# A change to a kernel

A Trainium2 kernel in raw Bass. Each change is traced through the code before it is run; then its result is given, and at the end why.

## The inputs

From the reference program:

~~~python
D_MODEL = 1024
BATCH = 1
SEQ = 256
DEPTH = 2
CHUNK = 64
MIX_WIDTH = D_MODEL
RWKV_HEADS = 8
RWKV_HEAD_DIM = 64
RWKV_WIDTH = RWKV_HEADS * RWKV_HEAD_DIM
DECAY_LORA = 64
ICL_LORA = 64
GATE_LORA = 128
RWKV_IN = 3 * RWKV_WIDTH + DECAY_LORA + ICL_LORA + GATE_LORA
RET_HEADS = 4
RET_QK_DIM = 64
RET_V_DIM = 128
RET_QK_WIDTH = RET_HEADS * RET_QK_DIM
RET_V_WIDTH = RET_HEADS * RET_V_DIM
RET_IN = 2 * RET_QK_WIDTH + 2 * RET_V_WIDTH
PROJ_WIDTH = RWKV_IN + RET_IN
D_FF = 2816
ROPE_BASE = 10000.0
NORM_EPS = 1e-6
LN_X_EPS = 64e-5
HEAD_DIM = 64
A_Q_HEADS = 8
A_KV_HEADS = 2
A_GROUP = A_Q_HEADS // A_KV_HEADS
WINDOW = 128
BLOCK = 128
ROPE_THETA = 500000.0
ROPE_DIM = HEAD_DIM // 4
A_WIDTH = A_Q_HEADS * HEAD_DIM
KV_WIDTH = A_KV_HEADS * HEAD_DIM
B_GROUPS = 8
B_GROUP_DIM = 64
B_WIDTH = B_GROUPS * B_GROUP_DIM
CHUNK_2 = 128
EVEN_IN_WIDTH = A_WIDTH + 2 * KV_WIDTH + 2 * B_WIDTH
EVEN_MIX_WIDTH = A_WIDTH + B_WIDTH
POOL_WINDOWS = (2, 4, 8, 16)
MEM_LEN = 256
def setup_inputs(seed=0):
    out = dict(first_inputs(seed))
    for name, value in second_inputs(seed + 1).items():
        if name != "x":
            out[name + "_2"] = value
    return out
def setup_inputs(seed=0):
    import zlib
    import numpy as np
    out = dict(_drawn_inputs(seed))
    spreads = {}
    factors = {'ln_x_b': 2.745,
     'l0_sinks_2': 8.0,
     'l0_sgu_ln_g_2': 2.97,
     'l0_sgu_ln_b_2': 8.0,
     'l1_ln3_b_2': 2.861}
    for name, (base, spread) in spreads.items():
        noise = np.random.default_rng([zlib.crc32(name.encode()), seed]).standard_normal(out[name].shape)
        drawn = base * np.exp(spread * noise) if base else spread * noise
        out[name] = __import__('jax').numpy.asarray(drawn.astype(out[name].dtype))
    for name, factor in factors.items():
        out[name] = (out[name] * factor).astype(out[name].dtype)
    return out
~~~

## The kernel

This version passes the check below. Parts that the changes do not touch are left out, as marked.

~~~python
from contextlib import ExitStack
import numpy as np
import concourse.bass as bass
from concourse import mybir
F32 = mybir.dt.float32
F32R = mybir.dt.float32r
BF16 = mybir.dt.bfloat16
I32 = mybir.dt.int32
ALU = mybir.AluOpType
ACT = mybir.ActivationFunctionType
AX = mybir.AxisListType
ds = bass.ds
P = 128
D = 1024
S = 256
# ... lines 16 to 21 left out
RW = RH * RN
# ... lines 23 to 29 left out
RETH = 4
DECAY = -float(np.exp(-0.5))
GW = 416
STEPS_FFN = FF // P
TURNS_FFN = STEPS_FFN // 2
T_IDENT, T_CUMI, T_CUMX, T_TOT, T_LMASK, T_LEV, T_ROT, T_DIST = 0, 128, 256, 384, 392, 904, 1672, 1800
T_RES = T_DIST
T_DW = 384
T2 = T_DIST + RETH * T_DW
T_SWA, T_TRI, T_INV, T_LT = 0, 384, 512, 520
T2_SMALL = 536
T_POOL = T2 + T2_SMALL
# ... lines 42 to 46 left out
W0 = 448
# ... lines 48 to 67 left out
PAIR_CHUNKS = 12
PC = PAIR_CHUNKS * NP
NSLOT = 3
# ... lines 71 to 77 left out
def tables():
# ... lines 79 to 97 left out
    for h in range(RETH):
        lg = np.log(1.0 - 2.0 ** (-5.0 - h))
        for c0, js, qs in ((0, np.arange(P), np.arange(S)), (S, np.arange(P) + P, np.arange(P) + P)):
            w = np.exp(lg * np.abs(qs[None, :] - js[:, None])) * (js[:, None] // CHUNK <= qs[None, :] // CHUNK) / 8.0
            t[:, T_DIST + h * T_DW + c0:T_DIST + h * T_DW + c0 + len(qs)] = w
    q = np.arange(P)[:, None]
    t[:, T2:T2 + P] = np.where(i <= q, 0.0, -1e30)
    t[:, T2 + P:T2 + 2 * P] = np.where(i > q, 0.0, -1e30)
    t[:, T2 + 2 * P:T2 + 3 * P] = np.where(i <= q, 0.0, -1e30)
    t[:, T2 + T_TRI:T2 + T_TRI + P] = j <= i
    t[:, T2 + T_INV:T2 + T_INV + 8] = (np.float32(500000.0) ** (-(np.arange(8, dtype=np.float32) * 2.0 / 16))).astype(np.float32)
    t[:, T2 + T_LT:T2 + T_LT + 16] = [b < a for a in range(4) for b in range(4)]
    to = np.arange(S)[None, :]
    for g, win in enumerate(POOLS):
        for n in range(NT):
            js = np.arange(P)[:, None] + n * P
            c0 = T_POOL + (g * NT + n) * S
            t[:, c0:c0 + S] = ((js <= to) & (js > to - win)) / np.minimum(to + 1, win) - (js == to)
    r = t[:, T3:]
    r[:, R_IOTA:R_IOTA + P] = i
    r[:, R_BEFORE:R_BEFORE + P] = j < i
    r[:, R_ONE:R_ONE + P] = 1
    r[:, R_KEY:R_KEY + NE] = NE - 1 - np.arange(NE)
    r[:, R_ID:R_ID + NE] = np.arange(NE)
    r[:, R_RANK:R_RANK + NE * NE] = np.arange(NE * NE) // NE
    return t.astype(np.float32)
VEC_LAYER = 63
RSQ = 7
# ... lines 126 to 132 stand in the diff
NORMS = 3 * DEPTH + 1
MASKS = ((0, 0), (1, 0), (0, 1), (1, 1)) + tuple((lev, hf) for lev in range(2, 6) for hf in range(2))
SHIFTS = 5
LAST_TURN = 20
def both_blocks(nc, A, out):
    ctx = ExitStack()
    with ctx:
        def sb(name, shape, dt=F32):
            return ctx.enter_context(nc.sbuf_tensor(name, shape, dt))
        def sem(name):
            return ctx.enter_context(nc.semaphore(name))
        PS = ctx.enter_context(nc.psum_tensor("PS", [P, 8, 512], F32))
        tab = sb("tab", [P, T_RES])
        x = sb("x", [P, NT, D])
        xn_at = nc.sbuf_base
        xn = sb("xn", [P, NT, D])
        xT_at = nc.sbuf_base
        xTh = sb("xTh", [P, KB, S], F32R)
        xTl = sb("xTl", [P, KB, S], F32R)
# ... lines 152 to 156 left out
        whi = sb("whi", [P, 3, 1024], F32R)
# ... lines 158 to 175 left out
        par = sb("par", [P, 5, RW])
        RA_at = nc.sbuf_base
        RA = sb("RA", [P, 5376])
        RB_at = nc.sbuf_base
        RB = sb("RB", [P, 5888])
# ... lines 181 to 195 left out
        ring = [at(f"ring{n}", [P, 1024], F32, offset=o) for n, o in enumerate((
# ... lines 197 to 211 left out
        ident = tab[:, T_IDENT:T_IDENT + P]
        acc = PS[:, 0:4, :].rearrange("p b n -> p (b n)")
        prev = RA[:, 0:3584].rearrange("p (t n) -> p t n", t=NT)
        mu = RA[:, 3584:5376]
# ... lines 216 to 223 left out
        WL = RB[:, 0:512]
        GL = RB[:, 512:1024]
# ... lines 226 to 228 left out
        dist = RB[:, 1536:3072].rearrange("p (h n) -> p h n", h=RETH)
# ... lines 230 to 249 left out
        pf = par[:].rearrange("p a n -> p (a n)")
# ... lines 251 to 275 left out
        rt_tab = tab[:, P:P + T3_WIDTH]
        hTp = tab[:, 1024:1536]
        iota, before, ones = (rt_tab[:, c0:c0 + P] for c0 in (R_IOTA, R_BEFORE, R_ONE))
# ... lines 279 to 319 left out
        used = [sem(f"{m}_used") for m in ("gate", "up", "down")]
# ... lines 321 to 330 left out
        chunk_hi = sem("chunk_hi")
        chunk_lo = sem("chunk_lo")
        chunk_used = sem("chunk_used")
# ... lines 334 to 337 left out
        param_in = sem("param_in")
# ... lines 339 to 454 left out
            def step(ins):
                step.n += 1
                ins.then_inc(signal, 1)
                eng.wait_ge(signal, start + step.n)
            step.n = 0
            return step
        def shift_cols(n):
            return slice(ORDER[n] * GW, min((ORDER[n] + 1) * GW, RWKV_IN))
        block = ctx.enter_context(nc.Block())
        @block.sync
        def _(sp):
            sp.dma_start(ident, A["tables"][:, T_IDENT:T_IDENT + P]).then_inc(start_in, 16)
            sp.dma_start(x[:], A["x"][0].rearrange("(t p) d -> p t d", p=P)).then_inc(start_in, 16)
            def chunk_load(q, n4, src, free=chunk_lo):
                hold(sp, free, 4 * n4 + q % 4 + 1)
                sp.dma_start(chunk_raw(q, src.shape[1], src.shape[2]), src).then_inc(chunk_in[q % 4], 16)
            def step_load(m, turn, j, src):
                hold(sp, lo_done[m], 2 * turn + j + 1)
                dst = raw[:, m, j]
# ... lines 474 to 480 stand in the diff
                        if chunks is not None:
                            hold(sp, chunk_lo, chunks - 3 + j + 4)
                        step_load(0, t0 + g, j, wg[l].rearrange("(k p) f -> p k f", p=P)[:, :, cols])
                        if chunks is not None:
                            hold(sp, chunk_lo, chunks - 1 + j + 4)
                        step_load(1, t0 + g, j, wu[l].rearrange("(k p) f -> p k f", p=P)[:, :, cols])
# ... lines 487 to 493 stand in the diff
                    hold(sp, lo_done[m], steps + CR)
            def chunks_multiplied(chunks):
# ... lines 496 to 511 stand in the diff
                    for c in range(4):
                        chunk_load(c, 10 * l + n, w_in[:, 2 * c:2 * c + 2, cols])
                w_out = A["w_out"][l].rearrange("(k p) n -> p k n", p=P)
                def out_load(i):
                    j, c = OUT_CHUNKS[i]
                    chunk_load(i % 4, 10 * l + 8 + i // 4, w_out[:, 2 * c:2 * c + 2, j * 512:(j + 1) * 512])
                for i in range(4):
                    out_load(i)
                hold(sp, tilde, l + 1)
                sp.dma_start(par[:, 0], A["ln_x_w"][l].partition_broadcast(P)).then_inc(ln_in, 16)
                sp.dma_start(par[:, 1], A["ln_x_b"][l].partition_broadcast(P)).then_inc(ln_in, 16)
                for i in range(4, 8):
                    out_load(i)
                ffn_load(A["ffn2_w_gate"], A["ffn2_w_up"], A["ffn2_w_down"], l, 2 * TURNS_FFN * l + TURNS_FFN, 40 * l + 40)
            sp.dma_start(gain[:, 0], A["final_norm"].partition_broadcast(P)).then_inc(gain_in[0], 16)
            def by_row(w):
                return w.rearrange("(k p) n -> p k n", p=P)
            q = 40 * DEPTH
            unsplit = 0
            last_split = True
            def load2(w, c0, width, split=True):
                nonlocal q, unsplit, last_split
                for c in range(4):
                    if last_split:
                        chunk_load(q, (q - unsplit) // 4, by_row(w)[:, 2 * c:2 * c + 2, c0:c0 + width])
                    else:
                        chunk_load(q, q // 4, by_row(w)[:, 2 * c:2 * c + 2, c0:c0 + width], chunk_used)
                    q += 1
                if not split:
                    unsplit += 4
                last_split = split
            steps_split(4 * STEPS_FFN)
            load2(A["l0_w_in_2"], 0, W0)
            sp.dma_start(mem, A["mem_2"][0].rearrange("(t p) d -> p t d", p=P)).then_inc(pool_in, 16)
            for l in range(DEPTH):
                w = {n: A[f"l{l}_{n}_2"] for n in ("w_in", "w_out", "xq", "xkv", "xo", "e_gate", "e_up", "e_down")}
                if l == 0:
                    for j in range(1, 4):
                        load2(w["w_in"], j * W0, W0)
                    for dst, src in (
                        (pf[:, 0:T2_SMALL], A["tables"][:, T2:T2 + T2_SMALL]),
                        (sinks, A["l0_sinks_2"].partition_broadcast(P)),
                        (rbias, A["router_bias_2"].partition_broadcast(P)),
                        (pscale, A["l1_pool_scale_2"].rearrange("(k p) -> p k", p=P)),
                        (sgb, A["l0_sgu_b_2"].rearrange("g t -> t g")),
                        (rw, by_row(A["router_w_2"])),
                        (sgu_g, A["l0_sgu_ln_g_2"].partition_broadcast(P)),
                        (sgu_bb, A["l0_sgu_ln_b_2"].partition_broadcast(P)),
                        (pos_i, A["positions_2"][0].rearrange("(t p) -> p t", p=P)),
                        (sgw, A["l0_sgu_w_2"].rearrange("g t s -> t g s")),
                        (rt_tab, A["tables"][:, T3:T_ALL]),
                    ):
                        sp.dma_start(dst, src, allow_slow_non_contiguous=True).then_inc(par2_in, 16)
                    for j in range(4):
                        load2(w["xkv"], j * 512, 512, split=False)
                else:
# ... lines 568 to 570 left out
                    sp.dma_start(pool_t.rearrange("p g t n -> p (g t n)"), A["tables"][:, T_POOL:T3]).then_inc(pool_in, 16)
                    for g in range(4):
                        chunk_load(q, (q - unsplit) // 4, A["l1_pool_w_2"][g].rearrange("(c p) d -> p c d", p=P))
# ... lines 574 to 577 left out
                if l == 0:
                    for j in range(4):
                        load2(A["l1_xkv_2"], j * 512, 512)
                chunks_multiplied(q)
                t0 = 4 * TURNS_FFN + ND * TURNS_E * l
# ... lines 583 to 601 left out
                def pair_load(c):
                    p, part, slot = c // PAIR_CHUNKS, c % PAIR_CHUNKS, c % NSLOT
# ... lines 604 to 608 left out
                    elif c:
                        hold(sp, gat_psum, UNITS * (l + 1))
                    for e in range(2):
                        dst = ring[2 * slot + e][:]
                        if part < 8:
                            sp.dma_start(dst.rearrange("p (k f) -> p k f", k=2), half_of("e_up" if part < 4 else "e_gate", at_p[e], part % 4)).then_inc(p_in[slot], 16)
                        else:
                            sp.dma_start(dst, rows_of(at_p[e], part - 8)).then_inc(p_in[slot], 16)
                n = 0
                at_l = [None, None]
                def large_load():
# ... lines 620 to 622 left out
                    elif n < NC - 4:
# ... lines 624 to 666 left out
        def _(pool):
# ... lines 668 to 671 left out
            with pool.Fori(0, DEPTH) as l:
# ... lines 673 to 676 left out
                for t in range(NT):
                    for lev, hf in MASKS:
# ... lines 679 to 685 left out
                        mask = tab[:, T_LEV + lev * P:T_LEV + (lev + 1) * P]
# ... lines 687 to 693 left out
            with pool.Fori(0, 3 * DEPTH) as k:
# ... lines 695 to 697 left out
        def _(act):
# ... lines 699 to 701 left out
                    nc.scalar.activation(dst[:, 2 * b:2 * b + 2, :], PS[:, 4 + b, :], ACT.Copy).then_inc(xT_act, 2)
            def turn_split(r):
                for b in range(4):
                    act.wait_ge(xT_psum, 4 * r + b + 1)
                    nc.scalar.activation(xTh[:, 2 * b:2 * b + 2, :].rearrange("p k s -> p (k s)"), PS[:, 4 + b, :], ACT.Copy).then_inc(xT_act, 1)
            def turn_scaled(r, gains, banks=range(4), at=4):
                for b in banks:
                    act.wait_ge(xT_psum, 4 * r + b + 1)
                    for i in range(2):
                        k = 2 * b + i
                        last = nc.scalar.activation(xTh[:, k, :], PS[:, at + b, i * S:(i + 1) * S], ACT.Copy, scale=gains[:, k:k + 1])
                    last.then_inc(xT_act, 1)
            def squares():
                for t in range(NT):
                    nc.scalar.activation(xn[:, t], x[:, t], ACT.Square, scale=1.0 / 32, accum_out=rs_in[:, t:t + 1]).then_inc(sq_done, 1)
            def split(m, turn, j, slot=None, past=0):
                act.wait_ge(raw_in[m][j], 16 * (turn + past) + 16)
                if slot is None:
                    act.wait_ge(used[m], 2 * turn + j + 1)
# ... lines 721 to 727 stand in the diff
                act.wait_ge(chunk_in[c], 16 * n4 + 16)
                act.wait_ge(chunk_used, 4 * n4 + c + (3 if c % 2 else 1))
                nc.scalar.activation(whi[:, SPLIT_AT[c], 0:2 * width], raw[:, c // 2, c % 2, 0:2 * width], ACT.Copy).then_inc(chunk_hi, 1)
            def step(turn, j, more=True, ffn=False):
# ... lines 732 to 742 stand in the diff
                        step(t0 + g, j, ffn=True)
                step(t0 + TURNS_FFN - 1, 0, ffn=True)
                step(t0 + TURNS_FFN - 1, 1, False, ffn=True)
            def experts(l):
                t0 = 4 * TURNS_FFN + ND * TURNS_E * l
                t_end = t0 + ND * TURNS_E
                n = 0
                def split_e():
                    nonlocal n
                    act.wait_ge(e_raw_in(n), 16 * (t_end + NC // NRAW * l + n // NRAW + 1))
                    if n < 3:
                        act.wait_ge(used[n], 2 * t_end + 1)
                    elif n < NW:
                        act.wait_ge(p_used, PC * (l + 1))
                    else:
                        act.wait_ge(e_used, NC * l + n - NW + 1)
                    nc.scalar.activation(e_w(n)[0], e_raw(n), ACT.Copy).then_inc(e_hi, 1)
                    n += 1
                def silu_e(i):
# ... lines 762 to 774 left out
                for p in range(NP):
                    for s in range(3):
# ... lines 777 to 783 left out
                        if u + 1 < STEPS_D:
                            split(0, turn + j, 1 - j, past=past)
# ... lines 786 to 790 left out
                        if u + 1 < STEPS_D:
                            split(1, turn + j, 1 - j, past=past)
                        else:
                            split_e()
                        act.wait_ge(used[1], 2 * turn + j + 1 + 1)
                        nc.scalar.activation(gs[:, j], PS[:, 4 + j, 0:S], ACT.Silu).then_inc(silu_ready, 1)
                        split(2, turn, j, past=past)
                pair_out(NP - 1)
                for i in range(NL + 1):
                    if i < NL:
                        if i:
# ... lines 802 to 810 left out
                            else:
                                act.wait_ge(e_used, NC * l + gate_end(0))
                                gains(3 * l + 2, A[f"l{l}_ln3_g_2"], A[f"l{l}_ln3_b_2"])
# ... lines 814 to 829 left out
            norms = [A[name][l] for l in range(DEPTH) for name in ("ffn1_norm", "mix_norm", "ffn2_norm")] + [A["final_norm"]]
            for n, g in enumerate(norms):
# ... lines 832 to 838 left out
            with act.Fori(0, DEPTH) as l:
                t0 = 2 * TURNS_FFN * l
# ... lines 841 to 844 left out
                ffn(t0)
                def split_mix(q, width):
                    act.wait_ge(chunk_in[q % 4], 16 * (10 * l + q // 4) + 16)
                    if q == 0:
                        act.wait_ge(used[2], 2 * (t0 + TURNS_FFN))
                    if q == 2:
                        act.wait_ge(used[2], 2 * (t0 + TURNS_FFN) + 1)
                    if q > 2:
                        act.wait_ge(chunk_used, 40 * l + q + 2)
                    nc.scalar.activation(whi[:, MIX_SLOT[q % 3], 0:2 * width], raw[:, q % 4 // 2, q % 2, 0:2 * width], ACT.Copy).then_inc(chunk_hi, 1)
# ... lines 855 to 932 left out
                                split_mix(30 + lev, 512)
                            if t == 0 and hf == 1 and lev == 1:
                                act.wait_ge(ret_oc, l + 1)
                                nc.scalar.activation(sq, xn[:, :, RW:2 * RW], ACT.Square).then_inc(ret_sq, 1)
                    act.wait_ge(gT_psum, 2 * l + t + 1)
                    nc.scalar.activation(tl[:, 3, t], PS[:, 1, :], ACT.Copy).then_inc(gT_ready, 1)
                    for hf in range(2):
                        rows = slice(64 * hf, 64 * hf + 64)
                        act.wait_ge(u_psum, 4 * l + 2 * t + hf + 1)
                        nc.scalar.activation(U[rows], PS[rows, 2, :], ACT.Copy).then_inc(u_ready, 1)
                    if t:
                        turn_out(0)
                    else:
                        copy_turned(1)
                    act.wait_ge(y_psum, 2 * l + t + 1)
                    nc.scalar.activation(xn[:, t, 0:RW], PS[:, 1, :], ACT.Copy).then_inc(y_ready, 1)
                for q in range(35, 38):
                    split_mix(q, 512)
                turn_out(1)
# ... lines 952 to 958 stand in the diff
                ffn(t0 + TURNS_FFN)
                nc.scalar.activation(gainT[:], gainT_all[:, 3 * KB:6 * KB], ACT.Copy).then_inc(gain_turned, 1)
            def gains(k, g, b):
                act.wait_ge(norm_done, k + 1)
                act.dma_start(gain[:, 0], g.partition_broadcast(P)).then_inc(gain_in[0], 16)
                act.dma_start(gain[:, 1], b.partition_broadcast(P)).then_inc(gain_in[1], 16)
            def evac(n, dst, rooted=False):
                act.wait_ge(group_done, n + 1 + CR)
                b = 2 * (n % 2)
                if rooted:
                    for t in range(NT):
                        last = nc.scalar.activation(dst[:, t], PS[:, b + t, 0:dst.shape[2]], ACT.Copy, scale=root[:, t:t + 1])
                    last.then_inc(group_out, 1)
                    return
                nc.scalar.activation(dst, PS[:, b:b + 2, 0:dst.shape[2]] if len(dst.shape) == 3 else PS[:, b:b + 2, :], ACT.Copy)\
                    .then_inc(group_out, 1)
            def evac_turned(n, dst, j):
                act.wait_ge(group_done, n + 1 + CR)
                b = 2 * (n % 2)
                nc.scalar.activation(dst[:, 4 * j:4 * j + 4, :].rearrange("p k s -> p (k s)"), PS[:, b:b + 2, :].rearrange("p b n -> p (b n)"),
                                     ACT.Copy).then_inc(group_out, 1)
            q = 40 * DEPTH
            def split_chunks(count, width=512):
                nonlocal q
# ... lines 983 to 991 stand in the diff
                if l:
                    gains(3 * l, A[f"l{l}_ln1_g_2"], A[f"l{l}_ln1_b_2"])
                n = 20 + 14 * l
                r = 10 if l == 0 else 15
                if l == 0:
                    for j in range(4):
                        split_chunks(4 if j < 3 else 2, W0)
                        if j == 0:
                            act.wait_ge(rs_given, RSQ * DEPTH + 1)
                        evac(n + j, hid[:, :, j * W0:(j + 1) * W0], True)
                        if j == 0:
                            turn_rows(9, memT)
                    gains(3 * l, A[f"l{l}_ln1_g_2"], A[f"l{l}_ln1_b_2"])
                    act.wait_ge(par2_in, 176)
                    nc.scalar.activation(rws[:, :, 0], rw, ACT.Copy).then_inc(rw_split, 1)
                    n += 4
                    act.wait_ge(ang_ready, 1)
                    nc.scalar.activation(red, red, ACT.Sin).then_inc(hid_act, 1)
                    act.wait_ge(group_out, n + CR)
                    nc.scalar.activation(hid[:, :, 768:1792], hid[:, :, 768:1792], ACT.Gelu_apprx_tanh).then_inc(hid_act, 1)
                else:
                    n += 4
                    for j in range(2):
                        split_chunks(4 if j == 0 else 2)
                        evac(n + j, hid1[:, :, j * 512:(j + 1) * 512])
                    n += 2
                if l == 0:
# ... lines 1019 to 1034 left out
                    split_chunks(2)
                    turn_split(r)
                    split_chunks(6)
                else:
                    split_chunks(2, S)
                    turn_split(r)
                    split_chunks(2, S)
                    split_chunks(1)
# ... lines 1043 to 1045 left out
                    split_chunks(7)
# ... lines 1047 to 1049 left out
                split_chunks(2)
                turn_split(r)
                gains(3 * l + 1, A[f"l{l}_ln2_g_2"], A[f"l{l}_ln2_b_2"])
                for j in range(2):
                    split_chunks(4 if j == 0 else 2)
# ... lines 1055 to 1064 left out
                split_chunks(2)
                turn_split(r + 1)
                split_chunks(2)
                if l == 0:
                    nc.scalar.activation(memh[:], memT, ACT.Copy).then_inc(mem_split, 1)
                split_chunks(4)
                if l == 0:
                    split_chunks(2)
                turn_split(r + 2)
                nc.scalar.activation(xrh[:], x[:], ACT.Copy).then_inc(xr_split, 1)
                if l == 0:
                    split_chunks(1)
                act.wait_ge(re_asked, l + 1)
                nc.scalar.activation(lg, lg, ACT.Exp).then_inc(re_ready, 1)
                if l == 0:
                    split_chunks(3)
                    evac_turned(34, kT, 0)
                    split_chunks(4)
                    evac_turned(35, kT, 1)
                    split_chunks(4)
                    evac(36, vM[:, :, 0:512])
                    split_chunks(2)
                    evac(37, vM[:, :, 512:1024])
                first_split(4 * TURNS_FFN + ND * TURNS_E * l, NC // NRAW * l)
# ... lines 1089 to 1099 left out
                if l == 0:
                    act.wait_ge(e_used, NC)
                    split_chunks(2)
                    turn_split(14)
        @block.vector
        def _(dve):
# ... lines 1106 to 1129 left out
                    dve.wait_ge(xT_psum, 4 * r + b + 1)
                    nc.vector.tensor_copy(dst[:, 2 * b:2 * b + 2, :].rearrange("p k s -> p (k s)"), PS[:, 4 + b, :]).then_inc(xT_dve, 2)
            def turn_split(r, between=None):
                for b in range(4):
                    if b == 2 and between:
                        between()
                    dve.wait_ge(xT_act, 4 * r + b + 1)
                    f = slice(2 * b, 2 * b + 2)
                    nc.vector.tensor_tensor(xTl[:, f, :].rearrange("p k s -> p (k s)"), PS[:, 4 + b, :],
                                            xTh[:, f, :].rearrange("p k s -> p (k s)").bitcast(F32), ALU.subtract).then_inc(xT_dve, 1)
            def split_chunk(ns, c, width):
                dve.wait_ge(chunk_hi, 4 * ns + c + 1)
                nc.vector.tensor_tensor(wlo[:, SPLIT_AT[c], 0:2 * width], raw[:, c // 2, c % 2, 0:2 * width],
                                        whi[:, SPLIT_AT[c], 0:2 * width].bitcast(F32), ALU.subtract).then_inc(chunk_lo, 1)
            def split(m, turn, j, slot=None):
                w = m if slot is None else slot
                dve.wait_ge(hi_done[m], 2 * turn + j + 1)
                nc.vector.tensor_tensor(wlo[:, w], raw[:, m, j], whi[:, w].bitcast(F32), ALU.subtract).then_inc(lo_done[m], 1)
            def ffn_step(turn, j, more=True, ahead=False):
# ... lines 1149 to 1154 stand in the diff
                dve.wait_ge(silu_ready, 2 * turn + j + 1)
                nc.vector.tensor_tensor(h32[:, j], gs[:, j], scaled[:, j, S:2 * S], ALU.mult)
# ... lines 1157 to 1163 stand in the diff
                dve.wait_ge(root_spread, n + 1)
                own(nc.vector.tensor_copy(root_row, PS[:, 6, 0:S]))
                ffn_step(t0, 0, ahead=True)
                ffn_step(t0, 1)
                with dve.Fori(1, TURNS_FFN - 1) as g:
                    for j in range(2):
                        ffn_step(t0 + g, j)
                ffn_step(t0 + TURNS_FFN - 1, 0)
                ffn_step(t0 + TURNS_FFN - 1, 1, False)
                dve.wait_ge(tile_done, n + 1)
                for t in range(NT):
                    if t:
                        dve.wait_ge(used[2], 2 * (t0 + TURNS_FFN) + 1)
                    nc.vector.scalar_tensor_tensor(out=x[:, t], in0=acc[:, t * D:(t + 1) * D], scalar=0.5, in1=x[:, t], op0=ALU.mult, op1=ALU.add)\
                        .then_inc(xn_ready, 1)
            def heads(ap):
                return ap.rearrange("p t (h n) -> p t h n", h=RH)
            def per_head(ap):
                return ap.rearrange("p (t h) -> p t h", t=NT).unsqueeze(3).to_broadcast([P, NT, RH, RN])
# ... lines 1183 to 1187 left out
            with dve.Fori(0, DEPTH) as l:
                own = chain(dve, vec, l * VEC_LAYER)
                t0 = 2 * TURNS_FFN * l
                split(0, t0, 0)
                turn_scaled(4 * l, gainT[:, 0:KB])
                split(1, t0, 0)
                ask_root(3 * l)
                ffn(own, t0, 2 * l)
                def split_mix(q, width):
                    dve.wait_ge(chunk_hi, 40 * l + q + 1)
                    w = MIX_SLOT[q % 3]
                    nc.vector.tensor_tensor(wlo[:, w, 0:2 * width], raw[:, q % 4 // 2, q % 2, 0:2 * width],
                                            whi[:, w, 0:2 * width].bitcast(F32), ALU.subtract).then_inc(chunk_lo, 1)
                def shift(n, part):
                    cols = shift_cols(n)
                    pr, pv = proj[:, :, cols], prev[:, :, cols]
                    if part == 0:
                        dve.wait_ge(shift_in[n], 48 * l + 48)
                        if n == 0:
                            dve.wait_ge(param_in, 176 * l + 176)
                            dve.wait_ge(zero_row, l + 1)
                        own(TTop(pv, pv, pr, ALU.subtract))
                    elif part == 1:
                        own(TTop(pv, pv, row(mu[:, cols]), ALU.mult))
# ... lines 1212 to 1221 left out
                for n in range(1, 8):
# ... lines 1223 to 1226 left out
                    if n == 5:
                        dve.wait_ge(lora_out, l + 1)
                        TTop(sw, PS[:, 6:8, :], row(par[:, 0]), ALU.add).then_inc(z_ready, 1)
                        TTop(av, PS[:, 4:6, :], row(par[:, 1]), ALU.add).then_inc(z_ready, 1)
# ... lines 1231 to 1235 left out
                    if n == 6:
                        own(TTop(kk, k_, row(par[:, 2]), ALU.mult))
# ... lines 1238 to 1240 left out
                    if n == 6:
                        pq = proj[:, :, QCOL:VCOL].rearrange("p t (h n) -> p t h n", h=8)
                        cos = tab[:, T_ROT:T_ROT + 64].rearrange("p (t n) -> p t n", t=NT).unsqueeze(2).to_broadcast([P, NT, 8, 32])
                        sin = tab[:, T_ROT + 64:T_ROT + 128].rearrange("p (t n) -> p t n", t=NT).unsqueeze(2).to_broadcast([P, NT, 8, 32])
# ... lines 1245 to 1256 left out
                    if n == 7:
# ... lines 1258 to 1261 left out
                        own(nc.vector.scalar_tensor_tensor(out=av, in0=av, scalar=-1.0, in1=row(par[:, 3]), op0=ALU.add, op1=ALU.mult))
# ... lines 1263 to 1269 left out
                def masked(h):
# ... lines 1271 to 1273 left out
                    TTop(PT[:, h % 2], PS[:, 6 + h % 2, 0:T_DW], dist[:, h], ALU.mult).then_inc(ret_p, 1)
# ... lines 1275 to 1286 left out
                oh = o.rearrange("p t (h n) -> p t h n", h=RETH)
                lmask = tab[:, T_LMASK:T_LMASK + 512]
# ... lines 1289 to 1315 left out
                def head_scale(t):
# ... lines 1317 to 1322 left out
                    own(TTop(y, y, par[:, 0], ALU.mult))
                    own(TTop(y, y, par[:, 1], ALU.add))
# ... lines 1325 to 1327 left out
                def beside(t, lev):
                    if t == 0 and lev == 2:
                        dve.wait_ge(ret_sq, l + 1)
                        own(nc.vector.tensor_reduce(rs_in[:, 0:8], sq.rearrange("p t (h n) -> p (t h) n", h=RETH), AX.X, ALU.add))
                        nc.vector.tensor_scalar(rs_in[:, 0:8], rs_in[:, 0:8], 1.0 / 128, 1e-6, ALU.mult, ALU.add).then_inc(rs_asked, 1)
                    if t == 0 and lev == 3:
                        own(TTop(kk, kk, row(par[:, 4]), ALU.mult))
# ... lines 1335 to 1338 left out
                for t in range(NT):
# ... lines 1340 to 1373 left out
                    if t == 0:
# ... lines 1375 to 1377 left out
                        own(TTop(oh, oh, rs_out[:, 0:8].rearrange("p (t h) -> p t h", t=NT).unsqueeze(3).to_broadcast([P, NT, RETH, 128]), ALU.mult))
# ... lines 1379 to 1406 left out
                for j in range(2):
                    for q in range(37, 39) if j == 0 else range(39, 40):
                        split_mix(q, 512)
                    if j:
                        for m in range(2):
                            split(m, t0 + TURNS_FFN, 0)
# ... lines 1413 to 1419 left out
                ffn(own, t0 + TURNS_FFN, 2 * l + 1)
# ... lines 1421 to 1436 left out
            def split_chunks(count, width=512):
                nonlocal q
                for _ in range(count):
                    split_chunk(q // 4, q % 4, width)
                    q += 1
            def turn_for_group(r, width=512, turned=True):
                if turned:
                    dve.sem_inc(xn_ready, 2)
                split_chunks(1, width)
                turn_split(r, lambda: split_chunks(1, width))
            def residual(n, k):
                split_chunks(4)
# ... lines 1449 to 1459 left out
                split_chunks(2)
# ... lines 1461 to 1474 left out
            def window_attention():
                for j in range(4):
                    split_chunks(4 if j < 3 else 2, W0)
# ... lines 1478 to 1595 left out
            def experts(l):
                t0 = 4 * TURNS_FFN + ND * TURNS_E * l
                t_end = t0 + ND * TURNS_E
                def fill(count):
                    if l == 0:
                        split_chunks(count)
# ... lines 1602 to 1673 left out
                for m in range(2):
                    split(m, t0, 0)
# ... lines 1676 to 1712 left out
                for p in range(NP):
                    for s in range(3):
# ... lines 1715 to 1722 left out
                        if u + 1 < STEPS_D:
                            split(0, turn + j, 1 - j)
                            split(1, turn + j, 1 - j)
# ... lines 1726 to 1729 left out
                        split(2, turn, j)
# ... lines 1731 to 1765 left out
            split_chunks(1, W0)
            own(TTop(twin[0:2 * NE], ident[0:2 * NE, 0:NE], ident[0:2 * NE, NE:2 * NE], ALU.add))
            turn_scaled(8, gainT_all[:, 6 * KB:7 * KB])
            split_chunks(1, W0)
            ask_root(3 * DEPTH)
            for l in range(DEPTH):
# ... lines 1772 to 1778 left out
                else:
                    split_chunks(6)
                    turn_for_group(15, S)
                    split_chunks(2, S)
                    split_chunks(1)
# ... lines 1784 to 1788 left out
                    split_chunks(1)
# ... lines 1790 to 1793 left out
                split_chunks(6)
# ... lines 1795 to 1807 left out
        def _(pe):
            mm = nc.tensor.matmul
            pe.wait_ge(setup, 3)
            for m in range(3):
                pe.sem_inc(used[m], 1)
            pe.sem_inc(chunk_used, 4)
            pe.sem_inc(group_done, CR)
            pe.sem_inc(group_out, CR)
            def keep_busy(rounds, bank=7):
                with pe.Fori(0, rounds):
# ... lines 1818 to 1837 left out
                    last.then_inc(xT_psum, 1)
                if wait:
                    turned(r)
            def turned(r):
                pe.wait_ge(xT_act, 4 * r + 4)
                hold(pe, xT_dve, 4 * r + 4)
            def gate_up_half(turn, j, m, r=None):
                pe.wait_ge(lo_done[m], 2 * turn + j + 1 + CR)
                if m == 0:
                    pe.wait_ge(hT_ready, 2 * turn + j + 1)
                for k in range(KB):
                    if r is not None and m == 0 and k % 2 == 0:
                        pe.wait_ge(xT_dve, 4 * r + k // 2 + 1)
                    out_, ks = PS[:, 4 + j, m * S:(m + 1) * S], slice(k * P, (k + 1) * P)
                    mm(out_, whi[:, m, ks], xTh[:, k, :], start=(k == 0), stop=False)
                    mm(out_, whi[:, m, ks], xTl[:, k, :], start=False, stop=False)
                    last = mm(out_, wlo[:, m, ks], xTh[:, k, :], start=False, stop=(k == KB - 1))
                last.then_inc(used[m], 1)
            def gate_up(turn, j, r=None):
# ... lines 1857 to 1863 stand in the diff
                    ts = slice(t * P, (t + 1) * P)
                    for n in range(2):
                        out_, ns = PS[:, 2 * t + n, :], slice(n * 512, (n + 1) * 512)
                        mm(out_, hTh[:, j, ts], whi[:, slot, ns], start=opens, stop=False, skip_group_check=True)
                        mm(out_, hTh[:, j, ts], wlo[:, slot, ns], start=False, stop=False, skip_group_check=True)
                        last = mm(out_, hTl[:, j, ts], whi[:, slot, ns], start=False, stop=False, skip_group_check=True)
                    if ends and t == 0:
                        last.then_inc(tile_done, 1)
                last.then_inc(used[2], 1)
            def step(turn, j):
                gate_up(turn + j, 1 - j)
                down(turn, j)
            def ffn(t0, r, ask):
                for b in range(4):
                    mm(PS[:, b, :], zero[:, 0:P], zero[:], start=True, stop=False, skip_group_check=True)
                gate_up(t0, 0, r)
                pe.wait_ge(rs_given, ask + 1)
                for t in range(NT):
                    last = mm(PS[:, 6, t * P:(t + 1) * P], root[:, t:t + 1].to_broadcast([P, P]), ident, start=True, stop=True)
                last.then_inc(root_spread, 1)
                with pe.Fori(0, TURNS_FFN - 1) as g:
                    for j in range(2):
                        step(t0 + g, j)
                step(t0 + TURNS_FFN - 1, 0)
                down(t0 + TURNS_FFN - 1, 1, ends=True)
# ... lines 1889 to 1898 left out
            def gather(l):
                for part, end in enumerate(PICKED):
# ... lines 1901 to 1928 left out
                for u in range(UNITS):
# ... lines 1930 to 1934 left out
                    elif u % 2 == 0:
# ... lines 1936 to 1951 left out
            def experts(l):
                t0 = 4 * TURNS_FFN + ND * TURNS_E * l
# ... lines 1954 to 1968 left out
                def down_e(i):
# ... lines 1970 to 1974 left out
                    elif i < NL - 1:
# ... lines 1976 to 2005 left out
                def pair_chunk(p, c):
                    at_c = PAIR_CHUNKS * p + c
                    slot = at_c % NSLOT
                    pe.wait_ge(p_in[slot], 32 * (PC // NSLOT * l + at_c // NSLOT + 1))
# ... lines 2010 to 2013 left out
                    for k in range(2):
                        for e in range(2):
                            rows, cs = slice(HALF * e, HALF * e + HALF), slice(k * 512, (k + 1) * 512)
                            if c < 8:
                                kk_, c0 = 2 * (c % 4) + k, P * (p % 2) + HALF * e
                                last = mm(PS[rows, 6 + c // 4, :], xgp[p // 2][:, kk_, c0:c0 + HALF], ring[2 * slot + e][:, cs], start=(kk_ == 0), stop=(kk_ == KB - 1),
                                          skip_group_check=True)
                            else:
                                c0 = (c - 8) * P + HALF * e
                                last = mm(PS[rows, 6 + k, :], hTp[:, c0:c0 + HALF], ring[2 * slot + e][:, cs], start=(c == 8), stop=(c == 11), skip_group_check=True)
# ... lines 2024 to 2079 left out
            def group_end(n4):
                pe.wait_ge(chunk_used, 4 * n4 + 4 + 4)
                pe.sem_inc(group_done, 1)
            def group(n, n4, ns, slot, width, at=SPLIT_AT, of=(xTh, xTl), r=None, tiles=False):
                pe.wait_ge(group_out, n + 1)
                for c in range(4):
                    pe.wait_ge(chunk_lo, 4 * ns + c + 1 + 4)
                    if r is not None:
                        pe.wait_ge(xT_dve, 4 * r + c + 1)
                    for t in range(NT):
                        if tiles and c == 3 and t:
                            last.then_inc(tile_done, 1)
                        for i in range(2):
                            out_, k, ts, ws = PS[:, 2 * slot + t, 0:width], 2 * c + i, slice(t * P, (t + 1) * P), slice(i * width, (i + 1) * width)
# ... lines 2094 to 2096 left out
                    last.then_inc(chunk_used, 1)
                group_end(n4)
            def mix_at(n):
                return tuple(MIX_SLOT[(4 * n + c) % 3] for c in range(4))
# ... lines 2101 to 2103 left out
            with pe.Fori(0, DEPTH) as l:
                turn_x(4 * l)
                pe.wait_ge(gain_turned, l + 1)
                ffn(2 * TURNS_FFN * l, 4 * l, RSQ * l)
                turn_x(4 * l + 1)
                warm(3, 0)
                for n in range(8):
# ... lines 2111 to 2118 left out
                    if n == 4:
                        pe.wait_ge(lT_ready, l + 1)
                        pe.wait_ge(param_in, 176 * l + 176)
                        for t in range(NT):
                            ts = slice(t * P, (t + 1) * P)
                            mm(PS[:, 6 + t, :], lT[0:64, 0, ts], WL[0:64], start=True, stop=True)
                            last = mm(PS[:, 4 + t, :], lT[64:128, 0, ts], WL[64:128], start=True, stop=True)
                        last.then_inc(lora_out, 1)
                    if n == 5:
                        pe.wait_ge(z_ready, 2 * l + 2)
                        for t in range(NT):
                            last = mm(PS[:, 6 + t, :], lT[:, 1, t * P:(t + 1) * P], GL, start=True, stop=True)
                        last.then_inc(gate_psum, 1)
                        pe.wait_ge(sig_ready, 2 * l + 1)
                        for t in range(NT):
                            last = mm(PS[:, 4 + t, :], tab[:, T_CUMI:T_CUMI + P], sw[:, t], start=True, stop=True)
                        last.then_inc(cumi_psum, 1)
                    if n == 6:
                        pe.wait_ge(g_ready, l + 1)
                        for t in range(NT):
                            mm(PS[:, 6 + t, :], tab[:, T_CUMX:T_CUMX + P], sw[:, t], start=True, stop=True)
                        pe.wait_ge(exp_ready, 2 * l + 1)
                        for t in range(NT):
                            for q in range(4):
                                c0 = (4 * t + q) * 2
                                last = mm(PS[:, 4, c0:c0 + 2], sw[:, t, q * P:(q + 1) * P], tab[:, T_TOT:T_TOT + 2], start=True, stop=True)
# ... lines 2145 to 2198 left out
                for t in range(NT):
# ... lines 2200 to 2254 left out
                    for hf in range(2):
# ... lines 2256 to 2265 left out
                        elif ch == 1:
                            turn_queries(1)
                        elif ch:
# ... lines 2269 to 2299 left out
                for i, (j, c) in enumerate(OUT_CHUNKS):
# ... lines 2301 to 2305 left out
                    w = MIX_SLOT[(32 + i) % 3]
# ... lines 2307 to 2312 left out
                    last.then_inc(chunk_used, 1)
                    if i == 5 or i == 7:
                        pe.wait_ge(chunk_used, 40 * l + 32 + i + 1 + 4)
                        pe.sem_inc(group_done, 1)
                turn_x(4 * l + 3, True)
                ffn(2 * TURNS_FFN * l + TURNS_FFN, 4 * l + 3, RSQ * l + 6)
# ... lines 2319 to 2324 left out
            def memory_values(n):
                nonlocal n4
                slot = n % 2
                pe.wait_ge(group_out, n + 1)
                for c in range(4):
                    pe.wait_ge(chunk_in[c], 16 * n4 + 16)
                    w = chunk_raw(c, 2, 512)
                    for t in range(NT):
                        for i in range(2):
                            last = mm(PS[:, 2 * slot + t, :], memT[:, 2 * c + i, t * P:(t + 1) * P], w[:, i, :],
                                      start=(c == 0 and i == 0), stop=(c == 3 and i == 1))
                    last.then_inc(chunk_used, 1)
                group_end(n4)
                n4 += 1
            def group_turned(n, split, of=(xTh, xTl), r=None):
                nonlocal n4, ns
                slot = n % 2
                pe.wait_ge(group_out, n + 1)
                for c in range(4):
                    if r is not None:
                        pe.wait_ge(xT_dve, 4 * r + c + 1)
                    if split:
# ... lines 2347 to 2350 left out
                    for f in range(4):
                        out_ = PS[:, 2 * slot + f // 2, (f % 2) * S:(f % 2 + 1) * S]
                        for i in range(2):
                            k, ws = 2 * c + i, slice(i * 512 + f * P, i * 512 + (f + 1) * P)
                            opens, closes = k == 0 and f % 2 == 0, k == KB - 1
                            if split:
# ... lines 2357 to 2361 left out
                    last.then_inc(chunk_used, 1)
                group_end(n4)
                n4 += 1
                ns += split
            turn_x(8)
            warm(3, 0)
            for l in range(DEPTH):
                n = 20 if l == 0 else 38
                for j in range(4 if l == 0 else 2):
                    group2(n + j, W0 if l == 0 else 512, r=(8, 14)[l] if j == 0 else None)
# ... lines 2372 to 2428 left out
                else:
# ... lines 2430 to 2438 left out
                    for j in range(2):
                        pe.wait_ge(group_out, n + 1)
                        for g in range(2):
# ... lines 2442 to 2448 left out
                            last.then_inc(chunk_used, 1)
                        pe.wait_ge(chunk_used, 4 * n4 + 2 * j + 2 + 4)
# ... lines 2451 to 2519 left out
_INS = ["x", "ffn1_norm", "ffn1_w_gate", "ffn1_w_up", "ffn1_w_down", "mix_norm", "w_in", "shift_mu", "w0", "w_lora_up",
        "a0", "a_lora_up", "g_lora_up", "k_k", "k_a", "r_k", "ln_x_w", "ln_x_b", "w_out", "ffn2_norm", "ffn2_w_gate",
# ... lines 2522 to 2527 left out
def kernel(**inputs):
# ... lines 2529 to 2532 left out
    for name in _INS + ["tables"]:
        a = tables() if name == "tables" else np.ascontiguousarray(inputs[name])
# ... lines 2535 to 2540 left out
~~~

## The check

Each version is built for the chip and then run in the instruction-level simulator with its race detector on. The run must end, and the outputs must be finite and agree with the reference within bounds. A version can fail by a data race, a semaphore race, a deadlock, NaN or inf, wrong values, a read of memory that it has not written, or a refusal by the build. The simulator fills memory that was never written with NaN and refuses most reads of bytes that still belong to an earlier tile.

## Change 1, to the kernel above

~~~diff
--- before.py
+++ after.py
@@ -126,7 +126,7 @@
 SPLIT_AT = (0, 1, 2, 1)
 CR = 2
 ORDER = (3, 4, 1, 2, 0, 5, 6, 7)
-MIX_SLOT = (2, 0, 1)
+MIX_SLOT = (2, 1, 0)
 OUT_CHUNKS = ((0, 2), (0, 3), (1, 2), (1, 3), (0, 0), (0, 1), (1, 0), (1, 1))
 OUT_BANK = (2, 6)
 TURN_OUT = (2, 3, 0, 1)
@@ -474,7 +474,7 @@
                 if m < 2:
                     dst = dst.rearrange("p (k f) -> p k f", k=KB)
                 sp.dma_start(dst, src).then_inc(raw_in[m][j], 16)
-            def ffn_load(wg, wu, wd, l, t0, chunks=None):
+            def ffn_load(wg, wu, wd, l, t0, chunks=None, between=None):
                 def turn_load(g, chunks=None):
                     for j in range(2):
                         cols = ds((2 * g + j) * P, P)
@@ -487,7 +487,11 @@
                         step_load(2, t0 + g, j, wd[l, cols, :])
                 if chunks is not None:
                     turn_load(0, chunks)
-                with sp.Fori(0 if chunks is None else 1, TURNS_FFN) as g:
+                if between is not None:
+                    with sp.Fori(0, 4) as g:
+                        turn_load(g)
+                    between()
+                with sp.Fori(4 if chunks is None else 1, TURNS_FFN) as g:
                     turn_load(g)
             def steps_split(steps):
                 for m in range(2):
@@ -496,16 +500,17 @@
                 hold(sp, chunk_used, chunks + 4)
             with sp.Fori(0, DEPTH) as l:
                 w_in = A["w_in"][l].rearrange("(k p) n -> p k n", p=P)
-                ffn_load(A["ffn1_w_gate"], A["ffn1_w_up"], A["ffn1_w_down"], l, 2 * TURNS_FFN * l)
-                sp.dma_start(mu, A["shift_mu"][l].partition_broadcast(P)).then_inc(param_in, 16)
-                sp.dma_start(tab[:, P:T_RES], A["tables"][:, P:T_RES]).then_inc(param_in, 16)
-                for n, name in enumerate(("w0", "a0", "k_k", "k_a")):
-                    sp.dma_start(par[:, n], A[name][l].partition_broadcast(P)).then_inc(param_in, 16)
-                sp.dma_start(par[:, 4], A["r_k"][l].rearrange("h n -> (h n)").partition_broadcast(P)).then_inc(param_in, 16)
-                sp.dma_start(WL[0:64], A["w_lora_up"][l]).then_inc(param_in, 16)
-                sp.dma_start(WL[64:128], A["a_lora_up"][l]).then_inc(param_in, 16)
-                sp.dma_start(GL, A["g_lora_up"][l]).then_inc(param_in, 16)
-                sp.dma_start(dist, A["tables"][:, T_DIST:T2].rearrange("p (h n) -> p h n", h=RETH)).then_inc(param_in, 16)
+                def mix_params():
+                    sp.dma_start(mu, A["shift_mu"][l].partition_broadcast(P)).then_inc(param_in, 16)
+                    sp.dma_start(tab[:, P:T_RES], A["tables"][:, P:T_RES]).then_inc(param_in, 16)
+                    for n, name in enumerate(("w0", "a0", "k_k", "k_a")):
+                        sp.dma_start(par[:, n], A[name][l].partition_broadcast(P)).then_inc(param_in, 16)
+                    sp.dma_start(par[:, 4], A["r_k"][l].rearrange("h n -> (h n)").partition_broadcast(P)).then_inc(param_in, 16)
+                    sp.dma_start(WL[0:64], A["w_lora_up"][l]).then_inc(param_in, 16)
+                    sp.dma_start(WL[64:128], A["a_lora_up"][l]).then_inc(param_in, 16)
+                    sp.dma_start(GL, A["g_lora_up"][l]).then_inc(param_in, 16)
+                    sp.dma_start(dist, A["tables"][:, T_DIST:T2].rearrange("p (h n) -> p h n", h=RETH)).then_inc(param_in, 16)
+                ffn_load(A["ffn1_w_gate"], A["ffn1_w_up"], A["ffn1_w_down"], l, 2 * TURNS_FFN * l, between=mix_params)
                 steps_split(2 * STEPS_FFN * l + STEPS_FFN)
                 for n in range(8):
                     cols = slice(ORDER[n] * GW, (ORDER[n] + 1) * GW)
@@ -721,7 +726,7 @@
                 nc.scalar.activation(whi[:, m if slot is None else slot], raw[:, m, j], ACT.Copy).then_inc(hi_done[m], 1)
             def first_split(turn, past=0):
                 for m in range(2):
-                    if m == 1:
+                    if m == 0:
                         act.wait_ge(used[2], 2 * turn + 1)
                     split(m, turn, 0, past=past)
             def split_chunk(n4, c, width):
@@ -732,11 +737,15 @@
                 if more:
                     for m in range(2):
                         split(m, turn + j, 1 - j)
+                elif ffn:
+                    act.wait_ge(used[0], 2 * turn + j + 1 + 1)
+                    split(2, turn, j, 0)
                 act.wait_ge(used[1], 2 * turn + j + 1 + 1)
                 if ffn:
                     act.wait_ge(gu_scaled, 2 * turn + j + 1)
                 nc.scalar.activation(gs[:, j], scaled[:, j, 0:S] if ffn else PS[:, 4 + j, 0:S], ACT.Silu).then_inc(silu_ready, 1)
-                split(2, turn, j, 1 if ffn and not more else None)
+                if more or not ffn:
+                    split(2, turn, j)
             def ffn(t0):
                 with act.Fori(0, TURNS_FFN - 1) as g:
                     for j in range(2):
@@ -952,7 +961,7 @@
                 for q in range(38, 40):
                     split_mix(q, 512)
                 for m in range(2):
-                    act.wait_ge(chunk_used, 40 * l + 38 + m + 4)
+                    act.wait_ge(chunk_used, 40 * l + 39 + 4)
                     split(m, t0 + TURNS_FFN, 0)
                 turn_scaled(4 * l + 3, gainT[:, 2 * KB:3 * KB])
                 squares()
@@ -983,9 +992,8 @@
                 for _ in range(count):
                     split_chunk(q // 4, q % 4, width)
                     q += 1
-            split_chunks(1, W0)
             act.wait_ge(used[2], 8 * TURNS_FFN + 1)
-            split_chunks(1, W0)
+            split_chunks(2, W0)
             turn_scaled(8, gainT_all[:, 6 * KB:7 * KB])
             squares()
             for l in range(DEPTH):
@@ -1149,6 +1157,8 @@
                 if more and not ahead:
                     for m in range(2):
                         split(m, turn + j, 1 - j)
+                if not more:
+                    split(2, turn, j, 0)
                 dve.wait_ge(used[1], 2 * turn + j + 2)
                 nc.vector.tensor_tensor(scaled[:, j].rearrange("p (m s) -> p m s", m=2), PS[:, 4 + j, :].rearrange("p (m s) -> p m s", m=2),
                                         root_row.unsqueeze(1).to_broadcast([P, 2, S]), ALU.mult).then_inc(gu_scaled, 1)
@@ -1157,7 +1167,8 @@
                 nc.vector.tensor_tensor(hTh[:, j], gs[:, j], scaled[:, j, S:2 * S], ALU.mult).then_inc(h_ready, 1)
                 dve.wait_ge(h_ready, 2 * turn + j + 1)
                 nc.vector.tensor_tensor(hTl[:, j], h32[:, j], hTh[:, j].bitcast(F32), ALU.subtract).then_inc(hT_ready, 1)
-                split(2, turn, j, None if more else 1)
+                if more:
+                    split(2, turn, j)
             def ffn(own, t0, n):
                 for m in range(2):
                     split(m, t0, 1)
@@ -1857,7 +1868,7 @@
                 for m in range(2):
                     gate_up_half(turn, j, m, r)
             def down(turn, j, opens=False, ends=False):
-                slot = 1 if ends else 2
+                slot = 0 if ends else 2
                 pe.wait_ge(lo_done[2], 2 * turn + j + 1 + CR)
                 pe.wait_ge(hT_ready, 2 * turn + j + 1 + CR)
                 for t in range(NT):
~~~

### Trace

1. Hunks in order.
 a. `MIX_SLOT` goes from (2, 0, 1) to (2, 1, 0): slots of `whi`/`wlo` for mix chunks, on Act, DVE and PE.
 b. `ffn_load` gains `between`: Fori(0, 4), then the callback, then Fori(4, TURNS_FFN).
 c. The 11 parameter DMAs become `mix_params`, issued after turn 3 of ffn1: `mu`, `tab`, `par`, `WL`, `GL`, `dist`, `param_in`.
 d. `first_split`: the `used[2]` wait moves to m == 0.
 e. Act `step`: the last FFN step splits the down weights into slot 0, before silu, behind a `used[0]` wait.
 f. Before ffn2 both splits wait for `chunk_used` 40l + 43.
 g. Second block: the `used[2]` wait precedes both first chunks.
 h. DVE `ffn_step`: the low half of the last down weights goes to slot 0, before scaling.
 i. PE `down`: `slot = 0 if ends`.

2. Turn coverage. STEPS_FFN = 2816 / 128 = 22, so TURNS_FFN = 11. ffn1 passes `chunks=None` and `between=mix_params`: turns 0..3, the callback, then 4..10, each once. ffn2 passes `chunks`, so turn 0 is loaded by `turn_load(0, chunks)` and the loop starts at 1. `raw_in` counts keep the order of turns.

3. Does `param_in` still total 176 per layer? `mu` 1, `tab` 1, four `par`, `par[:, 4]`, two `WL`, `GL`, `dist`: 11 × 16 = 176. The waits `param_in, 176 * l + 176` fit. Layer 1 issues its DMAs only after ffn1 turn 3 of layer 1, so a layer 0 wait cannot be met by them.

4. Can the earlier DMAs overwrite live bytes? `step_load` holds on `lo_done[m]` at 2·turn + j + 1, with two credits (PE's waits on the same counter add `CR`). At local turn 3, j = 1, m = 2, that demands the down split of local step 5. DVE makes that after `hT_ready` work of step 5, so layer l−1 and the startup of this FFN (`turn_scaled`, `ask_root`, `root_spread`) lie behind it. Layer 0's readers of `par`, `dist`, `WL` and `tab` fed its mixing result, which had to reach x before its ffn2.

5. Do buffers of the repeated FFN step alias these targets? Their placement is left out. The old position was after the issue of turn 10, which required the split of local step 19 only, so steps 20 and 21 (with `scaled`, `gs`, `h32`, `hTh`, `root_row`) could already overlap the same DMAs. A step buffer aliasing them would have had no ordering there either. `ident` is columns 0..127 and the table DMA starts at P. The printed lines show no conflict.

6. Last FFN step, global step s = 2·turn + 1. Slot 0 was last read by the gate half of s, whose `last.then_inc(used[0], 1)` brings `used[0]` to 1 + s + 1, with one startup credit. Act waits `used[0], 2 * turn + j + 1 + 1` = s + 2, exactly that value. The final matmul of the half reads `wlo[:, 0]`, and the Trainium skill's TensorE page says matmuls start and end in program order, so both halves of slot 0 are free. DVE reaches its `wlo[:, 0]` write through `hi_done[2]`, after Act's wait.

7. Can the new order deadlock? PE issues `gate_up(turn, 1)` inside `step(turn, 0)`, before `down(turn, 0)`. Its gate half needs `lo_done[0]`, given by splits in the preceding Act and DVE steps, and `hT_ready` at s + 1, which with two credits means s − 1 completions, i.e. steps 0..s−2. Neither depends on the last silu. So Act gets `used[0]`, splits; DVE gets `hi_done[2]`, splits; both then wait for `used[1]`, from the up half. DVE scales, Act does silu, DVE completes hT, and `down(..., ends=True)` runs. No cycle.

8. Duplicate or missing splits? For `more` true, both engines keep the trailing `split(2, turn, j)`. For the last FFN step only the early one runs. Act's non-FFN case keeps its trailing one. `hi_done[2]` and `lo_done[2]` gain one per step. PE reads slot 0 for it, matching both writers.

9. Start of the mix. Chunk 0 goes to slot 2; the wait `used[2], 2 * (t0 + TURNS_FFN)` covers every down but the last, which reads slot 0. Chunk 1 goes to slot 1, without its own wait: was the up half finished? Act waited `used[1]` at s + 2 in the last step, so yes. Chunk 2 goes to slot 0 behind `used[2], ... + 1`, the last down. For q = 3 the wait `chunk_used` 40l + 5 minus four credits means one chunk of this layer consumed, the previous tenant of slot 2. q = 20 requires 18 consumed, through chunk 17, which is also q − 3. PE's `mix_at` and the out loop index `MIX_SLOT` by the same chunk numbers.

10. End of the mix. 37 % 3 = 1 gives slot 1, 38 % 3 = 2 gives slot 0, 39 gives slot 2. The gate split needs chunk 38 consumed: 40l + 39 + 4 is 39 chunks, 0..38. The up split needs 37, covered too. PE consumes 38 from splits both engines make earlier, so the later gate split adds no cycle. Slot 2 is next written in the first ffn2 step after `used[1]`, issued on PE behind chunk 39.

11. Start of ffn1 in layer 1. Layer 0's final down still may read slot 0. `first_split` with m == 0 waits `used[2], 2 * turn + 1`, i.e. one credit plus all 2·turn downs; the m == 1 split follows on the same engine. DVE's `split(0, t0, 0)` waits for `hi_done[0]`. The Act lines between `t0 = ...` and `ffn(t0)` are left out. Is it certain they call `first_split`? Not from print: an inline `split(0, t0, 0)` would have only `used[0]` and would race with the last down. The default `past=0` beside the one printed call that passes `past` points to another call, without being proof.

12. Other uses of `first_split`. Before the experts, the same wait value is merely taken one split earlier; those downs precede on PE. Nothing between the two splits gave it.

13. Second block. Chunk 0 uses `SPLIT_AT[0]` = 0, formerly unguarded, now the last down's slot. `used[2], 8 * TURNS_FFN + 1` = 89 is one credit plus 88 downs, and now precedes it. Chunk 1 writes slot 1, whose up half Act has already awaited. PE's last down needs nothing from Act after silu, so the wait ends. DVE follows `chunk_hi`.

14. Weighing. Every printed transition into and out of slot 0 has a matching wait, the counts agree and no cycle appears. The riskiest new access is the early write of `whi[:, 0]` in the last FFN step, closed by `act.wait_ge(used[0], 2 * turn + j + 1 + 1)`. The residual doubt is the unprinted start of Act's layer loop, where a data race would be the failure. The forecast is a pass.

Verdict before the run: it passes the check (chance of passing: 83 in 100).

### Result

The version passed the check. It also gave the right result on a Trainium2 chip.

## Why change 1 passed

A near version failed with a data race:

~~~text
RaceCondition: Single-core race (core 0)
WRITE(whi) without proper synchronization with prior op READ(whi) which is DVE instruction #366, but this WRITE is only synchronized with DVE instructions through #365.
Prior Instruction I-6315 : DVE TensorTensor wait:S[chunk_hi]>=R[DVE_tmp_6312] out=[dt.float32r@wlo_set:[[3072, 128], [1, 1024]]] in=[dt.float32@raw_set+2048:[[6144, 128], [1, 1024]], dt.float32@whi_set:[[3072, 128], [1, 1024]]] op=AluOpType.subtract  update:S[chunk_lo]++1
[cut]
~~~

From that version to this one:

~~~diff
--- before.py
+++ after.py
@@ -962,5 +962,5 @@
                     split_mix(q, 512)
                 for m in range(2):
-                    act.wait_ge(chunk_used, 40 * l + 38 + m + 4)
+                    act.wait_ge(chunk_used, 40 * l + 39 + 4)
                     split(m, t0 + TURNS_FFN, 0)
                 turn_scaled(4 * l + 3, gainT[:, 2 * KB:3 * KB])
~~~

The change is sound. The place where the near version broke is the end of the mix, where the gate and up splits for ffn2 reuse `whi` slots 0 and 1. With `MIX_SLOT = (2, 1, 0)`, 37 % 3 = 1 puts chunk 37 in slot 1 and 38 % 3 = 2 puts chunk 38 in slot 0. The gate split (m = 0) writes slot 0, so it must follow chunk 38.

`act.wait_ge(chunk_used, 40 * l + 39 + 4)` does that: with four startup credits it demands 39 chunks of this layer, 0 to 38.

The near version kept `40 * l + 38 + m + 4`. At m = 0 that is 38 chunks, 0 to 37. This fitted the old order (2, 0, 1), where chunk 37 held slot 0.

The message's prior read takes `raw_set+2048`, writes `wlo_set` at no offset and waits on `chunk_hi`. That fits `split_mix(38)`: `raw[:, 1, 0]`, slot 0. The message does not name the write, but the one line that differs changes the wait only at m = 0, so it is Act's gate split. Chunk 38's `chunk_used` comes from PE matmuls that read the `wlo` half DVE makes, so the larger count also orders DVE's read; PE's wait in the out loop is left out.

The rule comes from the code's counts and the message: a slot's reuse waits for its last tenant.

The trace in hindsight. The forecast was right. 

Step 10 decided it: "37 % 3 = 1 gives slot 1, 38 % 3 = 2 gives slot 0" and "39 chunks, 0..38" recount correctly. It spoke only of consumption by PE, not of DVE's read of `whi`, which the near version's message names; consumption covers that read too.

Step 14 named another access as the riskiest, while the near version's race lay at the place of step 10.

Steps 5 and 11 rested on left-out lines: the buffer placement and the opening of Act's layer loop. The simulator pass settles both doubts for the checker: no race was found there. The chip run gave the right result.

To carry over. When a change permutes the slots of a rotating buffer, recompute which item is the last tenant of each slot, and check that every later reuse waits for that item's count, or for one that PE raises behind it, rather than for the old order's.
